# A change to a kernel

A Trainium2 kernel in raw Bass. Each change is traced through the code before it is run; then its result is given, and at the end why.

## The inputs

From the reference program:

~~~python
D_MODEL = 1024
BATCH = 1
SEQ = 512
DEPTH = 1
HEAD_DIM = 64
Q_BLOCK = 128
A_HEADS = 4
A_PATTERNS = ((128, 1), (512, 4), (2048, 16))
A_GROUPS = 3
A_WIDTH = A_HEADS * HEAD_DIM
B_HEADS = 4
B_WIDTH = B_HEADS * HEAD_DIM
IDX_HEADS = 4
IDX_DIM = 64
TOPK_MAX = 256
C_HEADS = 4
C_WIDTH = C_HEADS * HEAD_DIM
C_LORA_W = 32
C_LORA_A = 32
C_LORA_G = 64
C_LORA_V = 16
C_IN = 3 * C_WIDTH + C_LORA_W + C_LORA_A + C_LORA_G
C_GN_EPS = 64e-5
D_HEADS = 4
D_INNER = D_HEADS * HEAD_DIM
D_GROUPS = 2
D_STATE = 64
D_CONV = 4
D_CHUNK = 128
D_XBC = D_INNER + 2 * D_GROUPS * D_STATE
D_NORM_EPS = 1e-5
N_BRANCH = 4
BRANCH_WIDTH = 256
N_EXPERT_GROUPS = 4
EXPERTS_PER_GROUP = 8
N_EXPERTS = N_EXPERT_GROUPS * EXPERTS_PER_GROUP
TOP_K_EXPERTS = 2
D_EXPERT = 512
MOE_BLOCK = 128
LN_EPS = 1e-5
DEEPNORM_ALPHA = (2 * DEPTH) ** 0.25
DEEPNORM_BETA = (8 * DEPTH) ** -0.25
IN_WIDTH = sum(size for _, size in IN_SEGMENTS)
_first_inputs = first_inputs
_narrow_inputs = first_inputs
def setup_inputs(seed=0):
    out = dict(first_inputs(seed))
    for name, value in second_inputs(seed + 1).items():
        if name != "x":
            out[name + "_2"] = value
    return out
def setup_inputs(seed=0):
    import zlib
    import numpy as np
    out = dict(_drawn_inputs(seed))
    spreads = {}
    factors = {'ctx_2': 8.0,
     'c_ctx_2': 5.579,
     'b_ada_2': 8.0,
     'g_attn_2': 8.0,
     'w_in_2': 3.884,
     'g_qa_2': 8.0,
     'w_uq_2': 8.0,
     'g_kva_2': 8.0,
     'w_ukv_2': 6.491,
     'g_mla_q_2': 8.0,
     'g_mla_k_2': 8.0,
     'g_na_q_2': 8.0,
     'g_na_k_2': 8.0,
     'rpb_2': 8.0,
     'w_mla_o_2': 6.539,
     'w_na_o_2': 4.628,
     'w_out_2': 3.965,
     'g_mlp_2': 6.758}
    for name, (base, spread) in spreads.items():
        noise = np.random.default_rng([zlib.crc32(name.encode()), seed]).standard_normal(out[name].shape)
        drawn = base * np.exp(spread * noise) if base else spread * noise
        out[name] = jnp.asarray(drawn.astype(out[name].dtype))
    for name, factor in factors.items():
        out[name] = (out[name] * factor).astype(out[name].dtype)
    return out
~~~

## The kernel

This version passes the check below. Parts that the changes do not touch are left out, as marked.

~~~python
from contextlib import ExitStack
import concourse.bass as bass
from concourse import mybir
F32 = mybir.dt.float32
I32 = mybir.dt.int32
U32 = mybir.dt.uint32
ALU = mybir.AluOpType
ACT = mybir.ActivationFunctionType
AX = mybir.AxisListType.X
P = 128
BANK = 512
BANKS = 8
T = 512
TT = T // P
# ... lines 15 to 21 stand in the diff
NEG = -1.0e30
A_G, A_H = 3, 4
A_W = A_H * HD
OFF_A = 0
OFF_B = OFF_A + 3 * A_G * A_W
B_W = 256
# ... lines 28 to 42 left out
        self.nc, self.A, self.out, self.groups = nc, A, out, 0
# ... lines 44 to 50 left out
    def __init__(self, pe, evac, on, tile=None, after=(), needs=(), other=None, pool="", reads=(), dma=False):
        self.dma = dma
        self.pe, self.evac, self.on, self.tile, self.other = pe, evac, on, tile, other
        self.after, self.needs, self.pool, self.reads = tuple(after), tuple(needs), pool, tuple(reads)
class Entry:
    def __init__(self, head, parts, n, turns, masks=None):
        self.head, self.parts, self.n, self.turns, self.masks = head, parts, n, turns, masks
# ... lines 58 to 76 left out
class Chain:
    def __init__(self, eng, sem):
        self.eng, self.sem, self.n = eng, sem, 0
    def __call__(self, ins):
        self.n += 1
        ins.then_inc(self.sem, 1)
        self.eng.wait_ge(self.sem, self.n)
    def post(self, ins):
        self.n += 1
        ins.then_inc(self.sem, 1)
class Stage:
# ... lines 88 to 90 left out
        self.ctx = ExitStack()
        self.sig = Signals(self.nc, self.name)
        return self
    def sb(self, name, shape, dt=F32):
        return self.ctx.enter_context(self.nc.sbuf_tensor(f"{self.name}_{name}", shape, dt))
# ... lines 96 to 99 left out
class Weights:
    def __init__(self, nc, ring, tiles, slots, groups_done):
        self.bufs = [ring[:, i, :] for i in range(RING)]
        self.tiles, self.groups_done = tiles, groups_done
        self.slot, self.prior, self.turn = [], [], []
# ... lines 105 to 112 left out
        self.landed = [nc.alloc_semaphore(name=f"weights_landed{s}") for s in range(max(slots))]
        self.issued, self.taken = 0, 0
        self.last_group = {}
    def view(self, i):
        _, k, n = self.tiles[i]
        return self.bufs[self.slot[i]][:, 0:k * n].rearrange("p (k n) -> p k n", k=k)
    def load(self, sp):
        while self.issued < len(self.tiles):
# ... lines 121 to 123 left out
            if self.prior[i] is not None:
                if self.prior[i] not in self.last_group:
                    break
                sp.wait_ge(self.groups_done, self.last_group[self.prior[i]])
            sp.dma_start(self.view(i), self.tiles[i][0]).then_inc(self.landed[self.slot[i]], 16)
            self.issued += 1
    def arrived(self, pe, i):
        pe.wait_ge(self.landed[self.slot[i]], 16 * self.turn[i])
def weight_tiles(w, c0, c1, width=BANK):
    k = w.shape[0] // P
    return [(w[:, c:min(c + width, c1)].rearrange("(k p) n -> p k n", p=P), k, min(width, c1 - c))
            for c in range(c0, c1, width)]
def group(pe, evac, on, tile=None, after=(), needs=(), other=None, pool="", reads=(), dma=False):
    return Group(pe, evac, on, tile, after, needs, other, pool, reads, dma)
def spread(groups, work):
    out, done = [], 0
# ... lines 140 to 143 left out
        done = upto
    return out
ALL_BANKS = {"": [(b, 1) for b in range(BANKS)]}
PAIRED_BANKS = {"scores": [(0, 2), (2, 2)], "": [(b, 1) for b in range(4, BANKS)]}
def products(M, name, groups, tiles=0, pools=ALL_BANKS, extra=None):
    nc, W = M.nc, M.weights
    sig, base = Signals(nc, name), M.groups
    used = {pool: [] for pool in pools}
    moved = {"v": sig["moved_v"], "s": sig["moved_s"], "g": sig["moved_g"]}
# ... lines 153 to 175 left out
        for on in "vsg":
# ... lines 177 to 184 left out
        def _(sp):
            if extra and "sync" in extra:
                extra["sync"](sp)
            W.load(sp)
            if extra and "late" in extra:
                extra["late"](sp)
# ... lines 191 to 222 left out
        def _(dve):
            mover(dve, "v")
        @block.scalar
        def _(act):
            mover(act, "s")
        @block.gpsimd
        def _(pool):
            if extra and "gpsimd" in extra:
                extra["gpsimd"](pool)
            if tally["g"]:
                mover(pool, "g")
    sig.close()
def move(eng, out, in_, scale=None):
    if on_scalar(eng):
        return eng.activation(out, in_, ACT.Copy, scale=1.0 if scale is None else scale)
    if scale is None:
        return eng.tensor_copy(out, in_)
    return eng.tensor_scalar(out, in_, scale, None, ALU.mult)
def matmuls(pe, out, pairs):
    for j, (lhsT, rhs) in enumerate(pairs):
        last = pe.matmul(out, lhsT, rhs, start=(j == 0), stop=(j == len(pairs) - 1))
    return last
def column_groups(M, tile, c0, width, xT, out, on="v", scale=None, rows=T, evac=None, needs=()):
    w = M.weights.view(tile)
    k = w.shape[1]
    groups = []
    for r0 in range(0, rows, BANK):
        n = min(BANK, rows - r0)
        def pe(pe_, bank, r0=r0, n=n):
            return matmuls(pe_, bank[0:width, 0:n],
                           [(w[:, j, c0:c0 + width], xT[:, j, r0:r0 + n]) for j in range(k)])
        def ev(eng, bank, link, r0=r0, n=n):
            if evac:
                return evac(eng, bank[0:width, 0:n], link, r0, n)
            return move(eng, out[:, r0:r0 + n], bank[0:width, 0:n], scale)
        groups.append(group(pe, ev, on, tile, needs=needs))
    return groups
def row_groups(M, tile, c0, width, xT, outs, on="vs", rows=T, evac=None, needs=()):
    w = M.weights.view(tile)
    k = w.shape[1]
    groups = []
    for t in range(rows // P):
        def pe(pe_, bank, t=t):
            return matmuls(pe_, bank[:, 0:width],
                           [(xT[:, j, t * P:(t + 1) * P], w[:, j, c0:c0 + width]) for j in range(k)])
        def ev(eng, bank, link, t=t):
            if evac:
                return evac(eng, bank[:, 0:width], link, t)
            return move(eng, outs(t), bank[:, 0:width])
        groups.append(group(pe, ev, on[t % len(on)], tile, needs=needs))
    return groups
def transposes(M, src, dst, rows, cols, on="vs", evac=None, needs=None):
    groups = []
    for j in range(cols):
        for t0 in range(0, rows, 4):
# ... lines 278 to 282 left out
            def ev(eng, bank, link, j=j, t0=t0, n=n):
                if evac:
                    return evac(eng, bank[:, 0:n * P], link, j, t0, n)
                return move(eng, dst(j, t0, n), bank[:, 0:n * P])
# ... lines 287 to 289 left out
def attend(M, st, name, quads, heads, nk, chunks, bufs=None, pool="scores"):
    slots = 3
    S, PT = bufs or (st.sb(f"{name}_S", [P, slots, heads, nk]), st.sb(f"{name}_PT", [P, 2, 2, chunks, 2 * P]))
    part_max = st.sb(f"{name}_part_max", [P, 4, heads, 2])
    neg_max = st.sb(f"{name}_neg_max", [P, 4, heads])
    total = st.sb(f"{name}_total", [P, 4, heads])
# ... lines 296 to 326 left out
        free = turned.get(i - slots, [])
# ... lines 328 to 337 left out
        def ev(dve, _, link):
            link(dve.reciprocal(scale[:, i % 4, :], total[:, i % 4, :]))
            for e, entry in enumerate(steps[i][2]):
                s = S[:, i % slots, e, 0:entry.n]
                last = dve.tensor_scalar(s, s, scale[:, i % 4, e:e + 1], None, ALU.mult)
            return last
# ... lines 344 to 347 left out
        free = (weighed[q - 2],) if q >= 2 else ()
# ... lines 349 to 374 left out
        done = [g for i in range(N) if steps[i][0] == q for g in turned[i]]
# ... lines 376 to 387 left out
    order = []
    for i in range(-2, N + 1):
        now = []
# ... lines 391 to 409 left out
    nc, sig = M.nc, st.sig
# ... lines 411 to 448 left out
    nc, sig = M.nc, st.sig
# ... lines 450 to 453 left out
    gs = transposes(M, lambda t, j: x_rows[:, t, j * P:(j + 1) * P],
                    lambda j, t0, n: M.xT[:, j, t0 * P:(t0 + n) * P], TT, DK)
# ... lines 456 to 459 left out
    gs[0].pe = first_pe
# ... lines 461 to 475 left out
    t0 = M.weights.taken
    nq = A_G * A_W
    gs = []
    for lo in range(0, 2 * nq, P):
        g, x = (lo % nq) // A_W, (lo % nq) // P
        dst, scale = (qT, HD ** -0.5) if lo < nq else (kT, None)
        def ev(eng, bank, link, r0, n, g=g, x=x, dst=dst, scale=scale):
            out = dst[:, x, :]
            if g:
                c = 4 if g == 1 else 16
                out, bank = class_order(out, g), bank.rearrange("p (i c) -> p i c", c=c)
            return move(eng, out, bank, scale)
# ... lines 488 to 507 left out
    gs, done = [], []
    for pair in range(2):
        for g, tiles in ((0, (0, 1)), (0, (2, 3)), (1, range(TT)), (2, range(TT))):
# ... lines 511 to 554 left out
    gs, out, in_ = [], [[], []], []
# ... lines 556 to 601 left out
    gs, weighed = [], []
    scales, turns = [], []
    for h in range(A_H):
        def scale(dve, _, link, h=h):
# ... lines 606 to 613 left out
    order = [0, 1, 2, 3, 4, 5, 6] + list(range(7, 15))
# ... lines 615 to 629 left out
        def weigh(pe, bank, pair=pair):
# ... lines 631 to 647 left out
        weighed.append(group(weigh, lambda eng, bank, link, pair=pair: move(eng, oT[:, pair, :], bank), "v",
                             needs=turns[h - 1] + turns[h]))
# ... lines 650 to 652 left out
    t0 = M.weights.taken
    gs = []
# ... lines 655 to 661 left out
    def both(pe, bank):
        for j in range(DK):
            for half in (0, HD):
                last = pe.matmul(bank[half:half + HD, :], w[:, j, 0:HD], M.xT[:, j, :], start=j == 0, stop=j == DK - 1)
        return last
# ... lines 667 to 683 left out
            def add(dve, _, link, t=t, h=h, n=n, r0=r0):
                s, r = mask[:, t, 0:n], relu[:, h, r0:r0 + n]
                if h == 0:
                    return dve.tensor_scalar(s, r, iw[:, t, h:h + 1], None, ALU.mult)
                return dve.scalar_tensor_tensor(s, r, iw[:, t, h:h + 1], s, ALU.mult, ALU.add)
            adds.append(group(None, add, "v", after=(logits[-1], *adds)))
        def choose(dve, _, link, t=t, n=n):
# ... lines 691 to 707 left out
        S = big[:, 0:A_H * A_COLS].rearrange("p (h n) -> p h n", h=A_H)
# ... lines 709 to 711 left out
            block = sa.sb("block", [P, P])
# ... lines 713 to 768 left out
        link = Chain(pool, st.sig["masks"])
        def keep(ap, pattern, base, cm, op=ALU.is_ge):
# ... lines 771 to 792 left out
    nc, A = M.nc, M.A
# ... lines 794 to 801 left out
        cols = sf.sb("cols", [P, 5, 2])
# ... lines 803 to 823 left out
    nc, A = M.nc, M.A
# ... lines 825 to 872 left out
                        def ev(eng, bank, link, dst=dst, par=par, t2=t2, mask=mask):
                            return eng.tensor_tensor(
                                dst[:, par, t2:t2 + 2, :, :].rearrange("p t h n -> p (t h) n"),
                                bank.rearrange("p (x n) -> p x n", n=P),
                                mask[:, :].unsqueeze(1).to_broadcast([P, 4, P]), ALU.mult)
# ... lines 878 to 892 left out
    nc, sig = M.nc, Signals(M.nc, "c_oper")
# ... lines 894 to 982 left out
    nc, sig = M.nc, Signals(M.nc, "c_double")
# ... lines 984 to 1022 left out
        def _(act):
            for lv in range(1, 6):
                for q in range(4):
                    if lv > 1:
                        act.wait_ge(sig["zxz_T"], 4 * (lv - 2) + q + 1)
                    act.wait_ge(sig["xz_made"], 4 * (lv - 1) + q + 1)
                    act.activation(four(xz, q), bank(q), ACT.Copy).then_inc(sig["xz"], 1)
# ... lines 1030 to 1065 left out
    nc, sig = M.nc, Signals(M.nc, "c_scan")
# ... lines 1067 to 1119 left out
        def _(act):
            for c in range(NCH):
                t, pb = c // 2, (c % 2) * CH
                act.wait_ge(sig["y_made"], c + 1)
                act.activation(y[pb:pb + CH, t, :], M.ps[pb:pb + CH, 6 + c % 2, 0:C_W], ACT.Copy
                               ).then_inc(sig["y"], 1)
# ... lines 1126 to 1158 left out
    nc, A, sig = M.nc, M.A, Signals(M.nc, "c_norm")
# ... lines 1160 to 1172 left out
        def _(sp):
            sp.dma_start(gw[:, :], row_bcast(A["c_gn_w"][0], C_W)).then_inc(sig["gains"], 16)
            sp.dma_start(gb[:, :], row_bcast(A["c_gn_b"][0], C_W)).then_inc(sig["gains"], 16)
        @block.scalar
        def _(act):
            act.wait_ge(sig["var"], 1)
            act.activation(s[:, 1, :], s[:, 1, :], ACT.Sqrt, bias=eps[:, :], scale=1.0 / HD
                           ).then_inc(sig["std"], 1)
# ... lines 1181 to 1201 left out
    nc, A = M.nc, M.A
# ... lines 1203 to 1270 left out
    nc, sig = M.nc, Signals(M.nc, "d_conv1")
# ... lines 1272 to 1274 left out
        one = st.sb("one", [4, T])
# ... lines 1276 to 1316 left out
    nc, sig = M.nc, Signals(M.nc, "d_ssd1")
# ... lines 1318 to 1343 left out
        def _(act):
            for i, (h, s) in enumerate(units):
                n = T - s * P
                act.wait_ge(sig["gaps"], i + 1)
                act.activation(fade[:, i % 2, 0:n], fade[:, i % 2, 0:n], ACT.Exp).then_inc(sig["faded"], 1)
# ... lines 1349 to 1386 left out
    nc, sig = M.nc, Signals(M.nc, "d_norm")
# ... lines 1388 to 1393 left out
        def _(act):
            act.wait_ge(sig["var"], 1)
            act.activation(s[:, 0, :], s[:, 0, :], ACT.Sqrt, bias=eps[:, :], scale=1.0 / P
                           ).then_inc(sig["std"], 1)
# ... lines 1398 to 1410 left out
def merge_groups(M, tile_of, xT, oT, merged, sg, tmp, tiles, needs=(), free=()):
    parts, used = [], []
    for n in range(len(oT)):
        for half in range(2):
# ... lines 1415 to 1425 left out
                def ev(eng, bank, link, slot=slot, n=n, t=t, cols=cols):
                    if n == 0:
                        return eng.tensor_tensor(merged[:, t, cols], sg[:, slot, :], bank, ALU.mult)
                    link(eng.tensor_tensor(tmp[:, slot, :], sg[:, slot, :], bank, ALU.mult))
                    return eng.tensor_tensor(merged[:, t, cols], merged[:, t, cols], tmp[:, slot, :],
                                             ALU.add)
# ... lines 1432 to 1438 left out
def merge(M, name, xT, oT, merged, tiles=TT):
    with Stage(M.nc, name) as st:
        sg = st.sb("sg", [P, 2, BANK])
        tmp = st.sb("tmp", [P, 2, BANK])
        t0 = M.weights.taken
        parts = merge_groups(M, lambda i: t0 + i, xT, oT, merged, sg, tmp, tiles)
# ... lines 1445 to 1453 left out
        sig = st.sig
        with nc.Block() as block:
            @block.sync
            def _(sp):
                sp.dma_start(g[:, 0, :], row_bcast(gain, D)).then_inc(sig["gains"], 16)
                sp.dma_start(g[:, 1, :], row_bcast(bias, D)).then_inc(sig["gains"], 16)
            @block.scalar
            def _(act):
                act.wait_ge(sig["stats"], 1)
                act.activation(rs[:, :], mv[:, :, 1], ACT.Sqrt, bias=eps[:, :]).then_inc(sig["std"], 1)
# ... lines 1464 to 1484 left out
    nc, A = M.nc, M.A
# ... lines 1486 to 1489 left out
        t0 = M.weights.taken
        def load(sp):
            sp.dma_start(x[:, :, :], by_rows(A["x"][0])).then_inc(st.sig["x"], 16)
        gs = []
        for half in range(2):
            def ev(eng, bank, link, t, half=half):
                if half == 0 and t == 0:
                    eng.wait_ge(st.sig["x"], 16)
                cols = slice(half * BANK, (half + 1) * BANK)
                return eng.scalar_tensor_tensor(x[:, t, cols], x[:, t, cols], ALPHA, bank, ALU.mult, ALU.add)
# ... lines 1500 to 1508 left out
def router(M, route):
    nc, A = M.nc, M.A
    with Stage(nc, "route") as st:
        sig = st.sig
# ... lines 1513 to 1536 left out
        with nc.Block() as block:
            @block.sync
            def _(sp):
                sp.dma_start(w[:, :, 0:4], A["r_group"][0].rearrange("(k p) n -> p k n", p=P)
                             ).then_inc(sig["w"], 16)
                sp.dma_start(w[:, :, 4:36], A["r_expert"][0].rearrange("(k p) n -> p k n", p=P)
                             ).then_inc(sig["w"], 16)
                sp.dma_start(wb[:, 0:4], row_bcast(A["r_group_b"][0], 4)).then_inc(sig["b"], 16)
                sp.dma_start(wb[:, 4:36], row_bcast(A["r_expert_b"][0], 32)).then_inc(sig["b"], 16)
# ... lines 1546 to 1561 left out
            def _(act):
                act.wait_ge(sig["centred"], 1)
                act.activation(ge[:, :, :], ge[:, :, :], ACT.Exp).then_inc(sig["exps"], 1)
                act.wait_ge(sig["gap"], 1)
                act.activation(s[:, 5, :], s[:, 5, :], ACT.Exp).then_inc(sig["exps"], 1)
            @block.gpsimd
            def _(pool):
# ... lines 1569 to 1582 left out
                pool.dma_start(M.slot_token.rearrange("(p n) o -> p (n o)", p=P), zero[:, :]
                               ).then_inc(sig["slots"], 16)
                pool.wait_ge(sig["slots"], 16)
                pool.wait_ge(sig["dest"], 1)
                for t in range(TT):
                    for c in range(2):
                        pool.indirect_dma_start(
                            out=M.slot_token, out_offset=bass.IndirectOffsetOnAxis(route.dest[:, c, t:t + 1], 0),
                            in_=token[:, t:t + 1], in_offset=None).then_inc(sig["slots"], 16)
                pool.wait_ge(sig["slots"], 16 * 9)
            @block.vector
            def _(dve):
# ... lines 1595 to 1620 left out
                dve.tensor_tensor(s[:, 5, :], s[:, 3, :], s[:, 2, :], ALU.subtract).then_inc(sig["gap"], 1)
# ... lines 1622 to 1658 left out
NE = 32
SPARE = 16
NBLK = NE // 2 + SPARE
FF = 512
def experts(M, route):
    nc = M.nc
    slot_rows = M.y_slot.rearrange("(p n) d -> n p d", n=NBLK)
    with Stage(nc, "moe") as st:
        sig, W = st.sig, M.weights
        idx = st.sb("idx", [P, NBLK], I32)
        xg = st.sb("xg", [P, 2, D])
        xgT = st.sb("xgT", [P, 2, DK, P])
        sg = st.sb("sg", [P, 2, FF])
        h = st.sb("h", [P, 2, FF])
        hT = st.sb("hT", [P, 2, FF])
        y = st.sb("y", [P, 2, D])
        t0, base, pairs = W.taken, M.groups, NE // 2
        turned, gs = [], []
        order, places = deep_order()
        index, at = {}, t0
        for name, n in order:
# ... lines 1680 to 1686 stand in the diff
            for k in range(chunks):
                ends = dict(start=k == 0, stop=k == chunks - 1)
                pe.matmul(bank[0:HALF, :], left(k)[:, 0:HALF], wa[:, k, cols], **ends)
                last = pe.matmul(bank[HALF:P, :], left(k)[:, HALF:P], wb[:, k, cols], **ends)
            return last
        def turn_x(n, half):
# ... lines 1693 to 1701 left out
        def store(act, n):
            act.dma_start(slot_rows[n], y[:, n % 2, :]).then_inc(sig[f"y_out{n % 2}"], 16)
# ... lines 1704 to 1740 left out
        def gathers(pool):
            pool.dma_start(idx[:, :], M.slot_token.rearrange("(p n) o -> p (n o)", p=P)).then_inc(sig["idx"], 16)
            pool.wait_ge(sig["idx"], 16)
            for n in range(pairs):
                if n >= 2:
                    pool.wait_ge(W.groups_done, base + turned[n - 2][1].number + 1)
# ... lines 1747 to 1749 left out
        products(M, "moe_main", gs, tiles=at - t0, extra={"sync": load_ctx, "gpsimd": gathers})
        with nc.Block() as block:
            @block.scalar
            def _(act):
                store(act, pairs - 1)
                for i in range(2):
# ... lines 1756 to 1766 stand in the diff
    y_ps = M.ps[:, 5:7, :].rearrange("p b n -> p (b n)")
    def blocks(eng, body):
        used = eng.value_load(route.expert[0:1, SPARE:SPARE + 1], min_val=0, max_val=SPARE)
        with eng.Fori(0, SPARE) as n:
            with eng.If(n < used):
                body(n)
    with nc.Block() as block:
# ... lines 1774 to 1794 left out
        def _(pe):
            def product(out, left, w, chunks, done_):
                for half in range(w.shape[2] // BANK):
                    last = matmuls(pe, out[:, half * BANK:(half + 1) * BANK],
                                   [(left(k), w[:, k, half * BANK:(half + 1) * BANK]) for k in range(chunks)])
                last.then_inc(sig[done_], 1)
# ... lines 1801 to 1828 left out
        def _(act):
            def body(n):
                act.wait_ge(sig["g_done"], n + 2)
                act.wait_ge(sig["h"], n + 1)
                act.activation(sg, g_ps, ACT.Silu).then_inc(sig["silus"], 1)
# ... lines 1834 to 1847 left out
            act.activation(done[:, :], M.ident[0:1, 0:1], ACT.Copy).then_inc(sig["done"], 1)
        @block.vector
        def _(dve):
            def body(n):
                dve.wait_ge(sig["x_turned"], n + 1)
                dve.wait_ge(sig["u_done"], n + 1)
                dve.tensor_copy(xgT.rearrange("p m n -> p (m n)"), x_ps).then_inc(sig["x_moved"], 1)
# ... lines 1855 to 1857 left out
                dve.tensor_tensor(h, sg, u_ps, ALU.mult).then_inc(sig["h"], 1)
# ... lines 1859 to 1861 left out
def combine_groups(M, st, x, loaded):
    A, route, sig = M.A, M.route, st.sig
# ... lines 1864 to 1878 left out
    def add(dve, link, t):
        dve.wait_ge(loaded(t), 16)
# ... lines 1881 to 1895 left out
    work, made, before = [], [], None
    for t in range(TT):
        sums = group(None, lambda eng, _, link, t=t: add(eng, link, t), "v")
        root = group(None, lambda eng, _, link, t=t: eng.activation(
            rs[:, t:t + 1], mv[:, t, 1:2], ACT.Sqrt, bias=M.ln_eps[:, :]), "s", after=(sums,))
        last = group(None, lambda eng, _, link, t=t: normalise(eng, link, t), "v", after=(root,))
        work += [sums, root] + ([before] if before else [])
        before = last
        made.append((last,))
    return work + [before], made, gather, gains
CTX = 256
TC = CTX // P
TA = (T + CTX) // P
MH, QK, NOPE, ROPE = 8, 96, 64, 32
# ... lines 1910 to 1914 left out
DFF = 4 * D
GRID_W, ROWS = 64, 8
EPS = 1e-6
RPB_H, RPB_W = 15, 31
WIN = 16
RPB_RUN = (RPB_W + 16) * 8
LAYERS = 2
def second_tiles(A):
    tiles = []
    for l in range(LAYERS):
# ... lines 1925 to 1927 left out
        tiles += weight_tiles(A["w_ukv_2"][l], 0, MH * 2 * HD, D)
        tiles += weight_tiles(A["w_uq_2"][l], 0, MH * QK)
        tiles += weight_tiles(w, OFF_NA, OFF_NA + 3 * NA_W)
        for n, o in enumerate(("w_mla_o_2", "w_na_o_2")):
            g = weight_tiles(w, n * D, (n + 1) * D)
# ... lines 1933 to 1941 stand in the diff
        self.bufs, self.last = bufs, ()
def rms_groups(M, st, name, x, tiles, heads, d, gain=None, rope=None, made=None, load=None, out=None, share=None):
    if share is None:
        own = st.sb(f"{name}_sq", [P, 2, heads * d])
        share = Squares([own[:, i, :] for i in range(2)])
    sq, before = [b[:, 0:heads * d] for b in share.bufs], share.last
# ... lines 1948 to 1956 left out
    def square(act, link, t):
        if load is not None:
            act.wait_ge(load(t), 16)
# ... lines 1960 to 1968 left out
        last = dve.tensor_tensor(oh, xh, rs[:, t, :].unsqueeze(2).to_broadcast([P, heads, d]), ALU.mult)
# ... lines 1970 to 1975 left out
        for half in range(2):
# ... lines 1977 to 1985 left out
    squares, sums, roots, scales, turns = [], [], [], [], []
    for t in range(tiles):
        after = (list(made[t]) if made else []) + list(before if t < 2 else ())
        if t >= 2:
            after.append((sums if heads > 1 else squares)[t - 2])
        squares.append(group(None, lambda eng, _, link, t=t: square(eng, link, t), "s", after=after))
# ... lines 1992 to 1995 left out
        scales.append(group(None, lambda eng, _, link, t=t: scale(eng, link, t), "v",
                            after=((roots if heads > 1 else squares)[t],)))
# ... lines 1998 to 2000 left out
    share.last = tuple((sums if heads > 1 else squares)[-2:])
# ... lines 2002 to 2026 left out
            def _(sp):
                sp.dma_start(c[:, 0, :], A["c_2"]).then_inc(sig["ada_in"], 16)
                sp.dma_start(c[:, 1, :], A["c_ctx_2"]).then_inc(sig["ada_in"], 16)
                for l in range(LAYERS):
                    sp.dma_start(self.b[:, l, :], A["b_ada_2"][l]).then_inc(sig["ada_b"], 16)
                sp.wait_ge(sig["ada_b"], 16 * LAYERS)
            @block.gpsimd
            def _(pool):
                link = Chain(pool, sig["ada_pool"])
                pool.memset(self.cs[:, :, :], 0.0).then_inc(sig["ada_zero"], 1)
                link(pool.memset(self.pick[:, :], 0.0))
                for q in range(4):
                    link(pool.affine_select(out=self.pick[:, :], in_=self.pick[:, :], compare_op=ALU.not_equal,
                                            fill=1.0, base=-32 * q, pattern=[[-1, 2]], channel_multiplier=1))
            @block.scalar
            def _(act):
                act.wait_ge(sig["ada_in"], 32)
                act.wait_ge(sig["ada_zero"], 1)
                act.activation(self.cs[:, :, 0:2].rearrange("p k s -> p s k"), c[:, :, :], ACT.Silu
                               ).then_inc(sig["ada_silu"], 1)
                act.wait_ge(sig["ada_silu"], 1)
# ... lines 2048 to 2127 left out
                def _(sp):
                    save(sp)
# ... lines 2130 to 2142 left out
    def ev(eng, bank, link, j, t0, n):
        dst = hT[:, j, t0 * P:(t0 + n) * P]
        if by_row:
            dst = dst.rearrange("p (c r) -> p r c", r=ROWS)
            bank = bank.rearrange("p (r c) -> p r c", r=ROWS)
        return scaled(eng, dst, bank, gain[:, j, s:s + 1], mod[:, shift + j, s:s + 1])
# ... lines 2149 to 2254 left out
def bias_groups(M, st, table, flip, flip_made):
# ... lines 2256 to 2275 left out
    def load(pool):
        for h in range(MH):
            pool.dma_start(
                rev[:, h // 2, h % 2, :],
                bass.AP(M.rpb_pad.tensor, h * ROWS * RPB_RUN, [[ROWS, WIN], [RPB_RUN, ROWS], [1, 2 * P]])
            ).then_inc(arrived[h // 2], 16)
# ... lines 2282 to 2301 left out
def neighbourhood_attention(M, L, l, hT, yT):
    nc, A = M.nc, M.A
    with Stage(nc, f"na{l}") as st:
# ... lines 2305 to 2366 left out
        for pair in range(MH // 2):
            for t0 in range(0, TT, 2):
                steps = []
                for t in (t0, t0 + 1):
                    entries = []
                    for h in (2 * pair, 2 * pair + 1):
# ... lines 2373 to 2380 left out
                        parts = [(0, q_t, kT[hp:hp + HD, pair, lo:lo + n], n)]
# ... lines 2382 to 2401 left out
def residual(x, gt):
    def ev(eng, bank, link, t, half):
        cols = slice(half * BANK, (half + 1) * BANK)
        link(eng.tensor_tensor(bank, bank, gt[:, cols], ALU.mult))
        return eng.tensor_tensor(x[:, t, cols], x[:, t, cols], bank, ALU.add)
    return ev
def stream_rows(M, t):
    return M.x_lat[t * P:(t + 1) * P, :]
def squared_relu(dst):
    def ev(eng, bank, link):
        if on_scalar(eng):
            link(eng.activation(dst, bank, ACT.Relu))
            return eng.activation(dst, dst, ACT.Square)
# ... lines 2415 to 2425 stand in the diff
        for c in range(DFF // P):
# ... lines 2427 to 2485 stand in the diff
    tiles += weight_tiles(A["w_ukv_2"][0], 0, MH * 2 * HD, D)
    tiles += weight_tiles(A["w_uq_2"][0], 0, MH * QK)
    tiles += weight_tiles(w, OFF_NA, OFF_NA + 3 * NA_W)
    for n, o in enumerate(("w_mla_o_2", "w_na_o_2")):
        g = weight_tiles(w, n * D, (n + 1) * D)
# ... lines 2491 to 2498 left out
CTX_COSTS = [10, 16, 8, 10, 13, 32, 16, 16, 40] + [12, 8, 12] * 2 + [16, 22] + [16] * 16 + [14, 14, 16, 20]
def deep_order():
    pairs, total = NE // 2, sum(CTX_COSTS)
    places = [2 * (pairs * sum(CTX_COSTS[:i]) // total) + 1 for i in range(len(CTX_COSTS))]
    order = []
# ... lines 2504 to 2507 left out
def context_sections(M, st, tile):
# ... lines 2509 to 2515 left out
    ins = st.sb("ins", [P, 5696])
    heads = st.sb("heads", [P, 5120])
    rows = M.ada.rows[:, :, :].rearrange("p s n -> p (s n)")
    S = rows[:, 0:3 * CTX].rearrange("p (s h n) -> p s h n", s=3, h=1)
# ... lines 2520 to 2528 left out
    def load(sp):
# ... lines 2530 to 2552 left out
    def normed(name, l, i, n, made=None, wait=None):
        xn = rows_of(heads, 0, D)
        work, done = rms_groups(M, st, name, x, TC, 1, D, made=made, load=wait, out=xn, share=squares)
# ... lines 2556 to 2592 left out
    def attention(name, parts, vs, out, at):
        PT = ins[:, at:at + 4 * TC * CTX].rearrange("p (a b c n) -> p a b c n", a=2, b=2, c=TC)
# ... lines 2595 to 2644 left out
    parts = merge_groups(M, lambda i: tile(9 + i), hT, y, merged, rows_of(heads, 0, BANK), rows_of(heads, 1024, BANK),
# ... lines 2646 to 2649 left out
    gt = heads[:, 4096:5120]
# ... lines 2651 to 2653 left out
    ev = residual(x, gt)
# ... lines 2655 to 2660 left out
    hidden = [cols_of(ins, 2048 * i, DK) for i in range(2)]
# ... lines 2662 to 2665 left out
    for k in range(4):
        made = []
        for i in range(2):
            w = M.weights.view(tile(17 + 4 * k + i))
            some = []
            for c in (0, 2):
# ... lines 2672 to 2676 left out
                dst = hidden[k % 2][:, 4 * i + c:4 * i + c + 2, :].rearrange("p k n -> p (k n)")
# ... lines 2678 to 2681 left out
        for half in range(2):
            sums = row_groups(M, tile(19 + 4 * k + half), 0, BANK, hidden[k % 2], None, on="v", rows=CTX, needs=made,
# ... lines 2684 to 2687 left out
    done = [(sections[-2][t], sections[-1][t]) for t in range(TC)]
# ... lines 2689 to 2694 left out
    ks, vs = (row_groups(M, tile(35 + i), 0, NA_W, hT, lambda t, b=b: b[:, t, :], rows=CTX)
              for i, b in enumerate((nk, nv)))
    nk_work, nk_made = rms_groups(M, st, "nk1", nk, TC, MH, HD, made=[(a,) for a in ks], share=squares)
    nk_turned = near_rows(1, 2, nk, nkT, nk_work, nk_made)
    near_saves = [group(None, lambda act, _, link: act.dma_start(M.ctx_nv[1], ins[:, 1024:2048]), "s",
                        after=vs, dma=True),
# ... lines 2701 to 2707 stand in the diff
        end = places[i + 1] if i + 1 < len(places) else slots - 1
        held = max([j for j, g in enumerate(section) if g.tile is not None], default=-1) + 1
        out[places[i]] += section[:held]
        tail, n = section[held:], end - places[i] + 1
        for j in range(n):
            out[places[i] + j] += tail[len(tail) * j // n:len(tail) * (j + 1) // n]
    return out
def second_block(M):
    nc, A = M.nc, M.A
    for l in range(LAYERS):
        last = l == LAYERS - 1
        with Stage(nc, f"layer{l}") as st:
# ... lines 2720 to 2727 left out
            with Stage(nc, f"mix{l}") as sm:
# ... lines 2729 to 2738 left out
                with Stage(nc, f"wout{l}") as so:
                    x = so.sb("x", [P, TT, D])
                    gt = so.sb("gt", [P, D])
                    products(M, f"gt1_{l}", gate_row_groups(M, L.mod, 2 * DK, 0, gt))
                    ev = residual(x, gt)
                    t0 = M.weights.taken
                    def load(sp):
                        for t in range(TT):
                            sp.dma_start(x[:, t, :], stream_rows(M, t)).then_inc(so.sig["x"], 16)
# ... lines 2748 to 2756 left out
                    work, done = rms_groups(M, so, "rms", x, TT, 1, D, made=made, out=xn)
                    products(M, f"wout_p{l}", gs[:TT] + gs[TT:] + work, tiles=2,
                             extra={"sync": load})
                    def save(sp):
                        for t in range(TT):
                            sp.dma_start(stream_rows(M, t), x[:, t, :]
                                         ).then_inc(so.sig["saved"], 16)
                        sp.wait_ge(so.sig["saved"], 16 * TT)
# ... lines 2765 to 2767 left out
def program(nc, A, out):
    M = Machine(nc, A, out)
    with ExitStack() as ctx:
        def sb(name, shape, dt=F32):
            return ctx.enter_context(nc.sbuf_tensor(name, shape, dt))
        M.ps = ctx.enter_context(nc.psum_tensor("ps", [P, BANKS, BANK], F32))
        ring = sb("ring", [P, RING, TILE])
        w_in = A["w_in"][0]
        branch = weight_tiles(w_in, 0, OFF_B)
        branch += weight_tiles(w_in, OFF_B, OFF_C)
        branch += weight_tiles(w_in, OFF_C, OFF_DZ)
        branch += weight_tiles(w_in, OFF_DZ, OFF_GATES)
        turns = weight_tiles(A["w_ada_2"][0], 0, 6 * D) + weight_tiles(A["w_ada_2"][1], 0, 6 * D)
# ... lines 2781 to 2787 stand in the diff
        tiles += weight_tiles(A["w_out"][0], 0, D)
        context = context_tiles(A)
        for what, n in deep_order()[0]:
            if what == "ctx":
                tiles.append(context[n])
# ... lines 2793 to 2799 left out
        for name, rows, n in (("ctx_k", QK, MH * CTX), ("ctx_v", P, TC * MH * HD), ("ctx_nk", P, 4 * CTX),
                              ("ctx_nv", P, TC * NA_W)):
            pair = [nc.dram_tensor(f"{name}{l}", [rows, n], F32).ap() for l in range(LAYERS)]
# ... lines 2803 to 2811 left out
        M.weights = Weights(nc, ring, tiles, slots, nc.alloc_semaphore(name="groups_done"))
        M.scratch_L = nc.dram_tensor("scratch_L", [4, T], F32).ap()
        M.x1 = nc.dram_tensor("x1_rows", [T, D], F32).ap()
        M.x_lat = nc.dram_tensor("x_lat", [T, D], F32).ap()
        M.slot_token = nc.dram_tensor("slot_token", [P * NBLK, 1], I32).ap()
        M.y_slot = nc.dram_tensor("y_slot", [P * NBLK, D], F32).ap()
        M.route = route = Route(sb("dest", [P, 2, TT], I32), sb("gate", [P, 2, TT]), sb("expert", [1, SPARE + 1], I32))
        M.ident = sb("ident", [P, P])
        M.eps = sb("eps", [P, 1])
        M.na_mask = sb("na_mask", [P, 3, 2 * WIN])
# ... lines 2822 to 2828 stand in the diff
                layer_constants(M, sc)
            M.ada = Ada(M, st)
            M.xT = st.sb("xT", [P, DK, T])
            oT = M.oT = [st.sb(f"o{n}T", [P, 2, T]) for n in range(4)]
            with Stage(nc, "x") as sx:
# ... lines 2834 to 2836 left out
            with Stage(nc, "deep") as sd:
                W = M.weights
# ... lines 2839 to 2872 left out
def kernel(**inputs):
# ... lines 2874 to 2876 left out
    ins = {"in_" + name: a for name, a in arrays(inputs).items()}
# ... lines 2878 to 2882 left out
~~~

## The check

Each version is built for the chip and then run in the instruction-level simulator with its race detector on. The run must end, and the outputs must be finite and agree with the reference within bounds. A version can fail by a data race, a semaphore race, a deadlock, NaN or inf, wrong values, a read of memory that it has not written, or a refusal by the build. The simulator fills memory that was never written with NaN and refuses most reads of bytes that still belong to an earlier tile. The race detector takes semaphore waits and drains, with what follows from them, as order. Queue order serves between TensorE's matmuls and transposes, except in the row-tile case below; on another engine it does not order a compute instruction's write after an earlier compute instruction's read, whatever the distance. It also counts as data races, when nothing orders them, two engines on one PSUM bank and 32-partition quadrant, reads included; two matmuls from different row tiles of one tiling mode into one bank and quadrant; and two Pool instructions in which different Q7 cores both read or both write the same 16 partitions, the cores being counted from each operand's start partition. A wait on an engine's compute instruction covers its earlier compute instructions. Most reads of SBUF or PSUM bytes last written under another tensor's name are refused, padding included.

## Change 1, to the kernel above

~~~diff
--- before.py
+++ after.py
@@ -15,7 +15,7 @@
 D = 1024
 DK = D // P
 HD = 64
-RING = 3
+RING = 4
 DEEP = 5
 TILE = DK * BANK
 WARM_UP = 5
@@ -1680,7 +1680,7 @@
             index[name, n] = at
             at += 1 if name == "ctx" else 2
         sc = st.ctx.enter_context(Stage(nc, "ctx"))
-        sections, load_ctx = context_sections(M, sc, lambda i: index["ctx", i])
+        sections, load_ctx, loose = context_sections(M, sc, lambda i: index["ctx", i])
         filler = by_slot(sections, places, 2 * pairs)
         def two(pe, bank, left, tile, cols, chunks):
             wa, wb = W.view(tile), W.view(tile + 1)
@@ -1756,11 +1756,11 @@
                     act.wait_ge(sig[f"y_out{i}"], 16 * (pairs // 2))
         with Stage(nc, "rest") as sr:
             spare_experts(M, sr, route, slot_rows, idx, xg[:, 0, :], xgT[:, 0, :, :], sg[:, 0, :], h[:, 0, :],
-                          hT[:, 0, :], y[:, 0, :])
-def spare_experts(M, st, route, slot_rows, idx, xg, xgT, sg, h, hT, y):
+                          hT[:, 0, :], y[:, 0, :], loose)
+def spare_experts(M, st, route, slot_rows, idx, xg, xgT, sg, h, hT, y, loose):
     nc, A, sig, ds = M.nc, M.A, st.sig, bass.ds
     done = st.sb("done", [1, 1])
-    wg, wu = M.weights.bufs[RING:RING + 2]
+    wg, wu = M.weights.bufs[RING], loose[:, 0:TILE]
     wd = M.xT[:, :, :].rearrange("p k n -> p (k n)")
     x_ps = M.ps[:, 0:2, :].rearrange("p b n -> p (b n)")
     g_ps, u_ps, h_ps = M.ps[:, 2, :], M.ps[:, 3, :], M.ps[:, 4, :]
@@ -1933,9 +1933,8 @@
             tiles += [g[0]] + weight_tiles(A[o][l], 0, D, D) + [g[1]]
         tiles += weight_tiles(A["w_out_2"][l], 0, D)
         tiles += weight_tiles(A["w_ff1_2"][l], 0, DFF)
-        for half in range(2):
-            for k in range(4):
-                tiles += weight_tiles(A["w_ff2_2"][l, k * D:(k + 1) * D], half * BANK, (half + 1) * BANK)
+        for k in range(4):
+            tiles += weight_tiles(A["w_ff2_2"][l, k * D:(k + 1) * D], 0, D)
     return tiles
 class Squares:
     def __init__(self, bufs):
@@ -2415,11 +2414,136 @@
         link(eng.tensor_scalar(dst, bank, 0.0, None, ALU.max))
         return eng.tensor_tensor(dst, dst, dst, ALU.mult)
     return ev
+def left_sum(i, link, eng, bufs, a11, a12, a21, a22):
+    one, two = bufs
+    if i == 1:
+        return eng.tensor_tensor(one, a21, a22, ALU.add)
+    if i == 2:
+        return eng.tensor_tensor(two, one, a11, ALU.subtract)
+    if i == 3:
+        return eng.tensor_tensor(one, a11, a21, ALU.subtract)
+    return eng.tensor_tensor(two, a12, two, ALU.subtract)
+def right_sum(i, link, eng, bufs, b11, b12, b21, b22):
+    one, two = bufs
+    if i == 1:
+        return eng.tensor_tensor(one, b12, b11, ALU.subtract)
+    if i == 2:
+        return eng.tensor_tensor(two, b22, one, ALU.subtract)
+    if i == 3:
+        return eng.tensor_tensor(one, b22, b12, ALU.subtract)
+    return eng.tensor_tensor(two, b21, two, ALU.subtract)
+def second_product(M, name, hidden, hT, gt, sums, last):
+    W = M.weights
+    half, rows, size = DK // 2, T // 2, TILE // 2
+    t0, parts = W.taken, DFF // D
+    R = [sums[:, i * size:(i + 1) * size].rearrange("p (k n) -> p k n", k=half) for i in range(2)]
+    S = [sums[:, (4 + i) * size // 2:(5 + i) * size // 2].rearrange("p (k n) -> p k n", k=half) for i in range(2)]
+    free = [hT[:, k, :] for k in range(DK)] + [sums[:, 3 * size + i * BANK:3 * size + (i + 1) * BANK] for i in range(6)]
+    order = ("1", "2", "5", "6", "7", "3", "4")
+    V = {(n, x): free[2 * i + x] for i, n in enumerate(order) for x in range(2)}
+    xs = hidden[:, 0:DK, :].rearrange("p k n -> p (k n)").rearrange("p (t d) -> p t d", d=D)
+    def a(k):
+        return [hidden[:, DK * k + half * j:DK * k + half * (j + 1), r * rows:(r + 1) * rows]
+                for r in range(2) for j in range(2)]
+    def b(k):
+        return [W.view(t0 + 2 * k + x)[:, half * j:half * (j + 1), :] for j in range(2) for x in range(2)]
+    def product(k, x, left, right, ev, on, needs, after=()):
+        return group(lambda pe, bank: matmuls(pe, bank, [(left[:, j, x * P:(x + 1) * P], right[:, j, :])
+                                                         for j in range(half)]),
+                     ev, on, t0 + 2 * k + 1, other=t0 + 2 * k, needs=needs, after=after)
+    def left(k, i, reads, after=()):
+        return group(None, lambda dve, _, link: left_sum(i, link, dve, S, *a(k)), "v", reads=reads, after=after)
+    def right(k, i, reads, after=()):
+        def ev(dve, _, link):
+            if i == 1:
+                W.arrived(dve, t0 + 2 * k)
+                W.arrived(dve, t0 + 2 * k + 1)
+            return right_sum(i, link, dve, R, *b(k))
+        return group(None, ev, "v", reads=reads, after=after)
+    def row(t):
+        if last:
+            return M.out[0].rearrange("(r u c) d -> u c r d", u=TT, c=WIN)[t]
+        return stream_rows(M, t)
+    gs, before, loaded = [], {}, [None] * TT
+    s1, r1 = left(0, 1, ()), right(0, 1, ())
+    s2, r2 = left(0, 2, (), (s1,)), right(0, 2, (), (r1,))
+    gs += [s1, r1, s2, r2]
+    for k in range(parts):
+        a11, a12, a21, a22 = a(k)
+        b11, b12, b21, b22 = b(k)
+        ends, now = k == parts - 1, {}
+        def add(n, x, left, right, needs, then=None, after=()):
+            v = V[n, x]
+            def ev(eng, bank, link, k=k):
+                if k == 0:
+                    return move(eng, v, bank)
+                total = eng.tensor_tensor(v, v, bank, ALU.add)
+                if then is None:
+                    return total
+                link(total)
+                return then(eng, link, x)
+            now[n, x] = product(k, x, left, right, ev, "s" if k == 0 else "v", needs,
+                                (before[n, x],) + tuple(after) if k else ())
+            return now[n, x]
+        def finish(dve, link, v, x, i, j):
+            cols, out = slice(j * BANK, (j + 1) * BANK), xs[:, 2 * i + x, j * BANK:(j + 1) * BANK]
+            link(dve.tensor_tensor(v, v, gt[:, cols], ALU.mult))
+            return dve.tensor_tensor(out, out, v, ALU.add)
+        def c11(dve, link, x):
+            link(dve.tensor_tensor(V["2", x], V["2", x], V["1", x], ALU.add))
+            return finish(dve, link, V["2", x], x, 0, 0)
+        def u2(dve, link, x):
+            link(dve.tensor_tensor(V["6", x], V["6", x], V["1", x], ALU.add))
+            link.post(dve.tensor_tensor(V["3", x], V["3", x], V["5", x], ALU.add))
+            link(dve.tensor_tensor(V["5", x], V["5", x], V["6", x], ALU.add))
+            return dve.tensor_tensor(V["3", x], V["3", x], V["6", x], ALU.add)
+        def c22(dve, link, x):
+            link.post(dve.tensor_tensor(V["5", x], V["5", x], V["7", x], ALU.add))
+            link(dve.tensor_tensor(V["7", x], V["7", x], V["6", x], ALU.add))
+            link(dve.tensor_tensor(V["4", x], V["4", x], V["7", x], ALU.add))
+            return finish(dve, link, V["5", x], x, 1, 1)
+        def c12(dve, link, x):
+            return finish(dve, link, V["3", x], x, 0, 1)
+        def c21(dve, link, x):
+            return finish(dve, link, V["4", x], x, 1, 0)
+        def both(n, left, right, needs, then=None, after=lambda x: ()):
+            gs.extend(add(n, x, left, right, needs, then if ends else None, after(x) if ends else ())
+                      for x in range(2))
+        both("1", a11, b11, ())
+        both("2", a12, b21, (), c11, lambda x: (now["1", x], loaded[x]))
+        both("5", S[0], R[0], (s1, r1))
+        s3, r3 = left(k, 3, (now["5", 1],), (s2,)), right(k, 3, (now["5", 1],), (r2,))
+        gs += [s3, r3]
+        both("6", S[1], R[1], (s2, r2), u2, lambda x: (now["1", x], now["5", x], before["3", x]))
+        s4, r4 = left(k, 4, (now["6", 1],)), right(k, 4, (now["6", 1],))
+        gs += [s4, r4]
+        both("7", S[0], R[0], (s3, r3), c22, lambda x: (now["6", x], before["4", x], loaded[2 + x]))
+        if not ends:
+            s1, r1 = left(k + 1, 1, (now["7", 1],)), right(k + 1, 1, (now["7", 1],))
+            gs += [s1, r1]
+        both("3", S[1], b22, (s4,), c12, lambda x: (now["6", x],))
+        if not ends:
+            s2 = left(k + 1, 2, (now["3", 1],), (s1,))
+            gs.append(s2)
+        both("4", a22, R[1], (r4,), c21, lambda x: (now["7", x],))
+        if not ends:
+            r2 = right(k + 1, 2, (now["4", 1],), (r1,))
+            gs.append(r2)
+        if k == 0:
+            loaded = [group(None, lambda act, _, link, t=t: act.dma_start(xs[:, t, :], stream_rows(M, t)), "s",
+                            reads=(now["4", 1],), dma=True) for t in range(TT)]
+            gs += loaded
+        before = now
+    for t in range(TT):
+        done = (now["2", t], now["3", t]) if t < 2 else (now["7", t - 2], now["4", t - 2])
+        gs.append(group(None, lambda act, _, link, t=t: act.dma_start(row(t), xs[:, t, :]), "s", after=done, dma=True))
+    products(M, name, gs, tiles=2 * parts)
 def mlp(M, L, l, hT, last):
     nc = M.nc
     with Stage(nc, f"mlp{l}") as st:
         hidden = st.sb("hidden", [P, DFF // P, T])
         gt = st.sb("gt", [P, D])
+        sums = st.sb("sums", [P, 9 * BANK * 2])
         products(M, f"gt2_{l}", gate_row_groups(M, L.mod, 5 * DK, 0, gt))
         t0 = M.weights.taken
         gs = []
@@ -2427,59 +2551,7 @@
             gs += column_groups(M, t0 + c // 4, (c % 4) * P, P, hT, None, "vs"[c % 2],
                                 evac=lambda eng, bank, link, r0, n, c=c: squared_relu(hidden[:, c, :])(eng, bank, link))
         products(M, f"ff1_p{l}", gs, tiles=8)
-        x = hT[:, :, :].rearrange("p k n -> p (k n)").rearrange("p (t d) -> p t d", d=D)
-        sig, W = st.sig, M.weights
-        t0, base = W.taken, M.groups
-        W.taken += 8
-        ev = residual(x, gt)
-        for half in range(2):
-            for k in range(4):
-                W.last_group[t0 + 4 * half + k] = base + 4 * half + k + 1
-        M.groups += 8
-        def bank_of(half, t):
-            return (half * TT + t) % BANKS
-        with nc.Block() as block:
-            @block.sync
-            def _(sp):
-                for t in range(TT):
-                    sp.dma_start(x[:, t, :], stream_rows(M, t)).then_inc(sig["x"], 16)
-                W.load(sp)
-                sp.wait_ge(sig["moved"], 2 * TT)
-                for t in range(TT):
-                    dst, src = stream_rows(M, t), x[:, t, :]
-                    if last:
-                        dst = M.out[0].rearrange("(r u c) d -> u c r d", u=TT, c=WIN)[t]
-                    sp.dma_start(dst, src).then_inc(sig["saved"], 16)
-                sp.wait_ge(sig["saved"], 16 * TT)
-            @block.tensor
-            def _(pe):
-                for half in range(2):
-                    for k in range(4):
-                        i = 4 * half + k
-                        w = W.view(t0 + i)
-                        W.arrived(pe, t0 + i)
-                        for t in range(TT):
-                            n = half * TT + t
-                            if k == 0 and n >= BANKS:
-                                pe.wait_ge(sig["moved"], n - BANKS + 1)
-                            for j in range(DK):
-                                last_ = pe.matmul(M.ps[:, bank_of(half, t), :],
-                                                  hidden[:, k * DK + j, t * P:(t + 1) * P], w[:, j, :],
-                                                  start=(k == 0 and j == 0), stop=(k == 3 and j == DK - 1))
-                            if k == 3 and t < TT - 1:
-                                last_.then_inc(sig["summed"], 1)
-                        last_.then_inc(W.groups_done, 1)
-            @block.vector
-            def _(dve):
-                link = Chain(dve, sig["chain"])
-                dve.wait_ge(sig["x"], 16 * TT)
-                for half in range(2):
-                    for t in range(TT):
-                        if t < TT - 1:
-                            dve.wait_ge(sig["summed"], half * (TT - 1) + t + 1)
-                        else:
-                            dve.wait_ge(W.groups_done, base + 4 * half + 4)
-                        ev(dve, M.ps[:, bank_of(half, t), :], link, t, half).then_inc(sig["moved"], 1)
+        second_product(M, f"ff2_{l}", hidden, hT, gt, sums, last)
 def context_tiles(A):
     w = A["w_in_2"][0]
     tiles = weight_tiles(w, OFF_CKV, OFF_NA) + weight_tiles(w, OFF_CQ, OFF_CKV)
@@ -2701,7 +2773,7 @@
                   group(None, lambda act, _, link: act.dma_start(M.ctx_nk[1], ins[:, 2048:3072]), "s",
                         after=nk_turned, dma=True)]
     sections += [ks + nk_work, vs + nk_turned + near_saves]
-    return sections, load
+    return sections, load, ins
 def by_slot(sections, places, slots):
     out = [[] for _ in range(slots)]
     for i, section in enumerate(sections):
@@ -2781,7 +2853,7 @@
         tiles = []
         for j, t in enumerate(branch):
             tiles += [t] + turns[2 * j:2 * j + 2]
-        slots = [RING + 1] * len(tiles)
+        slots = [RING] * len(tiles)
         for n in range(4):
             g = weight_tiles(w_in, OFF_GATES + n * D, OFF_GATES + (n + 1) * D)
             tiles += [g[0]] + weight_tiles(A["w_branch"][0, n], 0, D, D) + [g[1]]
@@ -2822,7 +2894,6 @@
         M.ln_eps = sb("ln_eps", [P, 1])
         M.mod = [sb(f"mod{l}", [P, 6 * DK, 2]) for l in range(LAYERS)]
         with Stage(nc, "mixers") as st:
-            M.weights.bufs.append(st.sb("ring_more", [P, TILE])[:, :])
             M.ones = st.sb("ones", [P, P])
             M.causal = st.sb("causal", [P, P])
             with Stage(nc, "const") as sc:
~~~

### Trace

1. The diff in order:
 - `RING` 3→4. The persistent `ring` grows by one 16 KiB tile, and `bufs` begins with four views.
 - `context_sections` also returns `ins` ([P, 5696]), called `loose`. It goes to `spare_experts`, where `wg = bufs[RING]` and `wu = loose[:, 0:TILE]`.
 - `w_ff2_2` tiles become (k, half 0), (k, half 1) for k = 0..3.
 - `left_sum`, `right_sum` and `second_product` are new: seven block products per k, with sums in `sums`, accumulators in `hT` and `sums`, and residual rows in `hidden[:, 0:8]`.
 - `mlp` gains `sums` [P, 9216]. The hand-written block with semaphores x, moved, summed, saved and chain goes.
 - `slots = [RING + 1]` becomes `[RING]`; `ring_more` goes.

2. Ring. Before, `bufs` had 3 views plus `ring_more`, so four slots for `branch`. Now there are 4 views and slots 4: the same count. `wg` is `bufs[4]`, an entry that the old slice `[3:5]` also reached. The append that makes it is left out.

3. `loose`: does 4096 columns fit? `ins` has 5696. It is the same tensor name at write and read, and its stage `sc` was entered on `st.ctx`, so it is still allocated in "rest". The context saves from `ins[:, 1024:3072]` are groups with `dma=True` inside `moe_main`. The wait that ends them lies in omitted lines.

4. Space in `mlp`: ring 65536 B, hidden 65536, gt 4096, sums 36864, a 16384 B hT. That is 188416 B per partition, plus `L` and small constants that are partly unprinted. Usable space is about 208 KiB = 212992 B. The total cannot be formed, and the printed part leaves 24576 B.

5. Layout of `sums`: size = 2048. R[0] is 0..2048 and R[1] 2048..4096, as [4, 512]. S[0] is 4096..5120 and S[1] 5120..6144, as [4, 256]. The six free pieces run 6144..9216, the end of 9·512·2. `free` has 8 + 6 = 14 entries for 7·2 products. Matmul shapes: left [128, 128], right [128, 512], one bank, four per group.

6. Algebra. S1 = a21+a22, S2 = S1−a11, S3 = a11−a21, S4 = a12−S2. T1 = b12−b11, T2 = b22−T1, T3 = b22−b12, T4 = b21−T2. C11 = P1+P2. `u2` gives V6 = P1+P6 = U2, V3 = P3'+P5+U2, V5 = P5+U2. V3 then takes its last P3 and becomes C12. `c22` gives V5 = U2+P5+P7 = C22, V7 = U3, V4 = P4'+U3. With T4's reversed sign, the final sum is C21. All four are right.

7. Weight order: `b(k)` reads tiles t0+2k+x as column half x and row half j, which matches the new list. Is a tile freed while VectorE still reads it? The last group naming both is "4", x=1; it needs r4, the last VectorE reader of tile k. r3 is needed by "7", earlier. For k=0, 1, 3 the waits `W.arrived(dve, ...)` sit in right sum i == 1. Closed.

8. Reuse of S and R. s3 and r3 overwrite S[0], R[0] with `reads=(now["5", 1],)`. s4, r4 follow "6", x=1. s1, r1 of k+1 follow "7", s2 follows "3", r2 follows "4". The matmuls carry `needs` on each sum. Each sum's previous reader is named.

9. Residual rows: `xs` overlays hidden k-tiles 0..7, all of a(0). They load after `now["4", 1]` of k=0, the last matmul on it, and left sums of k=0 are needed by earlier matmuls. `c11` waits `loaded[x]` for row 0·2+x; `c22` waits `loaded[2+x]`. `c12` and `c21` follow on the same engine. Saves name ("2","3") for t<2 and ("7","4") for t≥2, which are the four `finish` writers.

10. Closures: `v`, `x` and `then` are bound in each `add` call, and generators are consumed by `gs.extend` at once. At k=0, `before` is empty and the conditional avoids the lookup.

11. The chained tails at k=3, where `then` is set. `Chain.__call__` increments and waits; `post` only increments. In `u2` for x=0:
 - `link(V6 = V6+V1)`: waited.
 - `link.post(dve.tensor_tensor(V["3", x], V["3", x], V["5", x], ALU.add))` reads V5, no wait.
 - `link(dve.tensor_tensor(V["5", x], V["5", x], V["6", x], ALU.add))` writes V5; its wait comes after it is issued.
 Does anything stand between the read of V5 and the write of V5? V5, x=0 is `hT[:, 4, :]`, 512 fp32. Counter values: say n after V6, n+1 for the post, n+2 for V5. The only wait, for n+2, follows the write. Nothing makes the write wait for n+1.

12. Could queue order on VectorE close it? The check gives queue order only to TensorE and says that elsewhere it does not order a write after an earlier read, whatever the distance. The Trainium skill's VectorE page likewise calls the pipeline DRAIN a start-to-start gap and not a data-visibility fence. No drain instruction is printed here. The pair is unordered.

13. `c22` has the same shape: `link.post(V5 = V5+V7)` reads V7, then `link(V7 = V7+V6)` writes V7 with no wait between. The following `link` to V4 does come after a wait.

14. Other tails: `c11` links V2, then `finish` links v and writes out. `add` links `total` before `then`. These are ordered. In `u2` the last V3 write follows a wait on n+2, which covers the post.

15. Weighing: the layout, algebra, tile release and S/R reuse hold on the printed lines. The write-after-read pairs in `u2` and `c22` occur on every schedule, in both layers, for x=0 and 1, whatever the omitted mover does around a group, because both instructions sit inside one evacuation call. The first to be met is V5 in `u2` of layer 0's `ff2`. A build refusal for space is a lesser possibility. The forecast is a data race.

Verdict before the run: it fails with a data race (chance of passing: 8 in 100).

### Result

The version passed the check.

## Why change 1 passed

A near version failed with a data race:

~~~text
RaceCondition: Single-core race (core 0)
READ(mlp0_sums) without proper synchronization with prior op WRITE(mlp0_sums) which is DVE instruction #1896, but this READ is only synchronized with DVE instructions through #1894.
Prior Instruction I-16552 : DVE TensorTensor out=[dt.float32@mlp0_sums_set+6144:[[9216, 128], [1, 512]]] in=[dt.float32@mlp0_sums_set+6144:[[9216, 128], [1, 512]], dt.float32@layer0_hT_set+3072:[[4096, 128], [1, 512]]] op=AluOpType.add  update:S[ff2_0_chain_v]++1
[cut]
~~~

From that version to this one:

~~~diff
--- before.py
+++ after.py
@@ -1934,7 +1934,6 @@
         tiles += weight_tiles(A["w_out_2"][l], 0, D)
         tiles += weight_tiles(A["w_ff1_2"][l], 0, DFF)
-        for half in range(2):
-            for k in range(4):
-                tiles += weight_tiles(A["w_ff2_2"][l, k * D:(k + 1) * D], half * BANK, (half + 1) * BANK)
+        for k in range(4):
+            tiles += weight_tiles(A["w_ff2_2"][l, k * D:(k + 1) * D], 0, D)
     return tiles
 class Squares:
@@ -2501,5 +2500,5 @@
         def c22(dve, link, x):
             link.post(dve.tensor_tensor(V["5", x], V["5", x], V["7", x], ALU.add))
-            link.post(dve.tensor_tensor(V["7", x], V["7", x], V["6", x], ALU.add))
+            link(dve.tensor_tensor(V["7", x], V["7", x], V["6", x], ALU.add))
             link(dve.tensor_tensor(V["4", x], V["4", x], V["7", x], ALU.add))
             return finish(dve, link, V["5", x], x, 1, 1)
~~~

The riskiest place is the last-pass tail `c22`. Its sum into `V["7", x]` is read by the next instruction, `link(dve.tensor_tensor(V["4", x], V["4", x], V["7", x], ALU.add))`. The passing line is `link(dve.tensor_tensor(V["7", x], V["7", x], V["6", x], ALU.add))`. `Chain.__call__` increments and then waits for its own count, while `post` only increments.

The near version posted that sum. It also kept the old order of the `w_ff2_2` tiles; that other hunk changes which weights are read, not the waits inside `c22`. Its message names the pending write at `mlp0_sums` +6144, with inputs +6144 and `layer0_hT` +3072. By `free` and `order` these are `V["7", 0]` (piece 8) and `V["6", 0]` (piece 6). So #1896 is the posted sum, and synchronization reached only #1894, likely the linked `total`. The reader is likely the `V["4", 0]` sum; the cut message does not print it.

The deciding rule, from the message, the stated check and the Trainium skill's VectorE page, is that a same-engine read after write on VectorE needs a wait or an explicit drain between. That page measured stale tails on trn2 without a semaphore.

The remaining posts have no unwaited reader of their result. After `V["5", x]` in `c22` two linked sums come before `finish`. After `V["3", x]` in `u2` a linked sum comes before its next use.

The trace in hindsight. Steps 11 and 13 count the waits correctly: no semaphore wait stands inside either pair. The error is what steps 12 and 15 drew from that. They took `link.post(dve.tensor_tensor(V["3", x], V["3", x], V["5", x], ALU.add))` followed by the linked write of `V["5", x]` as a race that the detector would report, and step 15 took the `V["7", x]` pair in `c22` likewise. Step 7 also lists the weight waits for k=0, 1, 3 only; the right sum with i == 1 is made for k=2 as well, so its conclusion stands. Both pairs stand in the passing version, unflagged. The near run also passed over them and stopped at a read after write.

Under the stated check, queue order on VectorE does not order a write after an earlier read. Why these pairs are accepted no message says. Step 12 also stretched the skill page: its DRAIN warning and measurements concern a read after a write, not a write after a read.

The printed tails do show a pattern: `post` stands only where the next instruction does not read the result, and every result that the next instruction reads is linked. Step 13 saw the wait before the `V["4", x]` sum but passed it in one sentence as a side remark, though it is what keeps the version right. Whether the write-after-read pairs are safe on the chip is not run.

To carry over. Where chained VectorE sums mix an increment-only `post` with a waiting `link`, follow each posted result to its first reader and find the wait between.
